# An early scratch DMA on the scalar queue, placed ahead of the input loads in the rotary-embedding kernel's setup

A Trainium2 kernel in Tile, reviewed for correctness before it was run.

## The reference

~~~python
import numpy as np
def setup_inputs():
    batch, n_heads, seq, head_dim = (8, 8, 1024, 64)
    return {'x': np.random.randn(batch, n_heads, seq, head_dim).astype(np.float32), 'freqs': (1.0 / 10000 ** (2 * np.arange(head_dim // 2) / head_dim)).astype(np.float32), 'positions': np.arange(seq).astype(np.int32), 'scale': 0.5}
def reference(x: np.ndarray, freqs: np.ndarray, positions: np.ndarray, scale: float) -> np.ndarray:
    half = x.shape[-1] // 2
    scaled_positions = positions * scale
    angles = np.outer(scaled_positions, freqs)
    cos = np.cos(angles)
    sin = np.sin(angles)
    x_first, x_second = (x[:, :, :, :half].copy(), x[:, :, :, half:].copy())
    out_first = x_first * cos - x_second * sin
    out_second = x_first * sin + x_second * cos
    return np.concatenate([out_first, out_second], axis=-1).astype(np.float32)
import numpy as _np_drawn
_drawn = setup_inputs
def setup_inputs():
    _np_drawn.random.seed(35813958)
    return _drawn()
~~~

## The kernel before

This version passed the check below.

~~~python
from contextlib import ExitStack
import numpy as np
import concourse.bass as bass
import concourse.tile as tile
from concourse import bass_utils, mybir
from concourse._compat import with_exitstack
FP32 = mybir.dt.float32
FP16 = mybir.dt.float16
I32 = mybir.dt.int32
AF = mybir.ActivationFunctionType
ALU = mybir.AluOpType
_MAGIC = 12582912.0
_TWO_PI_DN = float(np.float32(np.uint32(0x40C90FDA).view(np.float32)))
@with_exitstack
def kernel_body(
    ctx: ExitStack,
    tc: tile.TileContext,
    x: bass.AP,
    freqs: bass.AP,
    positions: bass.AP,
    scale: bass.AP,
    out: bass.AP,
):
    nc = tc.nc
    pin = tc.keep_in_program_order
    B, Hh, S, D = x.shape
    NBH = B * Hh
    half = D // 2
    P = nc.NUM_PARTITIONS
    HEADS = 16
    HP = P // HEADS
    K = S // HP
    N = K * D
    NU = NBH // HEADS
    KH = K // 2
    NH = KH * D
    K8 = S // P
    G = P // HP
    W = K8 * half
    assert S % HP == 0 and D == 2 * half and NBH % HEADS == 0 and G * K8 == K
    fscale = float(scale)
    xv = x.rearrange("b h s d -> (b h s d)").rearrange("(u p n) -> u p n", p=P, n=N)
    ov = out.rearrange("b h s d -> (b h s d)").rearrange("(u p n) -> u p n", p=P, n=N)
    consts = ctx.enter_context(tc.tile_pool(name="consts", bufs=1))
    tmp = ctx.enter_context(tc.tile_pool(name="tmp", bufs=1))
    psum = ctx.enter_context(tc.tile_pool(name="psum", bufs=1, space=bass.MemoryType.PSUM))
    spread = ctx.enter_context(tc.tile_pool(name="spread", bufs=3, space=bass.MemoryType.PSUM))
    xin = ctx.enter_context(tc.tile_pool(name="xin", bufs=1))
    xout = ctx.enter_context(tc.tile_pool(name="xout", bufs=3))
    X0f = xout.tile([P, N], FP32, tag="O")
    Q = NH // 2
    pin(nc.sync.dma_start(out=X0f[:, :Q], in_=xv[0][:, NH : NH + Q]))
    pos_i64 = consts.tile([P, K8], positions.dtype)
    pin(nc.scalar.dma_start(out=pos_i64, in_=positions.rearrange("(p k) -> p k", k=K8)))
    freq_row = consts.tile([1, half], FP32)
    pin(nc.scalar.dma_start(out=freq_row, in_=freqs[None, :]))
    pin(nc.scalar.dma_start(out=X0f[:, Q:NH], in_=xv[0][:, NH + Q :]))
    X = [xin.tile([P, K, 2, half], FP16, name=f"X{u}") for u in range(NU)]
    Xf = [t.rearrange("p k h j -> p (k h j)") for t in X]
    one = consts.tile([P, G, HP], FP16)
    sel = consts.tile([P, G, HEADS, HP], FP16)
    coef = consts.tile([1, P], FP32)
    quarter = consts.tile([P, 1], FP32)
    pin(nc.gpsimd.dma_start(out=Xf[0][:, :NH], in_=xv[0][:, :NH]))
    pin(nc.gpsimd.memset(coef, fscale / (2.0 * np.pi)))
    pin(nc.gpsimd.memset(quarter, np.pi / 2.0))
    pin(nc.gpsimd.memset(one, 0.0))
    pin(nc.gpsimd.affine_select(
        out=one, in_=one, compare_op=ALU.not_equal, fill=1.0, base=0,
        pattern=[[-1, G], [-G, HP]], channel_multiplier=1,
    ))
    for u in range(1, NU):
        pin(nc.gpsimd.dma_start(out=Xf[u], in_=xv[u]))
    pin(nc.vector.tensor_copy(out=sel, in_=one.unsqueeze(2).broadcast_to((P, G, HEADS, HP))))
    cfreq = psum.tile([P, half], FP32)
    nc.tensor.matmul(out=cfreq, lhsT=coef, rhs=freq_row, start=True, stop=True)
    posf = consts.tile([P, K8], FP32)
    pin(nc.vector.tensor_copy(
        out=posf, in_=pos_i64.bitcast(I32).rearrange("p (k t) -> p k t", t=2)[:, :, 0]
    ))
    y = tmp.tile([P, K8, half], FP32)
    pin(nc.vector.tensor_tensor(
        out=y,
        in0=posf.unsqueeze(2).broadcast_to((P, K8, half)),
        in1=cfreq.unsqueeze(1).broadcast_to((P, K8, half)),
        op=ALU.mult,
    ))
    m = tmp.tile([P, K8, half], FP32)
    pin(nc.vector.tensor_scalar(out=m, in0=y, scalar1=_MAGIC, scalar2=None, op0=ALU.add))
    r = tmp.tile([P, K8, half], FP32)
    pin(nc.vector.scalar_tensor_tensor(
        out=r, in0=m, scalar=_MAGIC, in1=y, op0=ALU.subtract, op1=ALU.subtract
    ))
    tab = consts.tile([P, 2, K8, half], FP16)
    pin(nc.scalar.activation(out=tab[:, 0], in_=r, func=AF.Sin, bias=0.0, scale=-_TWO_PI_DN))
    ra = tmp.tile([P, K8, half], FP32)
    pin(nc.vector.tensor_scalar(
        out=ra.bitcast(I32), in0=r.bitcast(I32), scalar1=0x7FFFFFFF, scalar2=None, op0=ALU.bitwise_and
    ))
    pin(nc.scalar.activation(out=tab[:, 1], in_=ra, func=AF.Sin, bias=quarter, scale=-_TWO_PI_DN))
    T = consts.tile([P, 2, K, half], FP16)
    for g in range(0, G, 2):
        ps = spread.tile([P, 2, 2, W], FP32, tag="g")
        for i in range(2):
            nc.tensor.matmul(
                out=ps[:, i].rearrange("p t w -> p (t w)"),
                lhsT=sel[:, g + i].rearrange("s h q -> s (h q)"),
                rhs=tab.rearrange("s t k j -> s (t k j)"),
                start=True, stop=True,
            )
        dst = T[:, :, g * K8 : (g + 2) * K8, :].rearrange("p t (i k) j -> p i t (k j)", i=2)
        if g in (0, 4):
            pin(nc.vector.tensor_copy(out=dst, in_=ps))
        else:
            pin(nc.scalar.copy(out=dst, in_=ps))
    pin(nc.scalar.copy(out=Xf[0][:, NH:], in_=X0f[:, :NH]))
    for u in range(NU):
        OUT = xout.tile([P, N], FP32, tag="O")
        for s in range(2):
            ks = slice(s * KH, (s + 1) * KH)
            ns = slice(s * NH, (s + 1) * NH)
            Xs = X[u][:, ks]
            sin_b = T[:, 0, ks].unsqueeze(2).broadcast_to((P, KH, 2, half))
            cos_b = T[:, 1, ks].unsqueeze(2).broadcast_to((P, KH, 2, half))
            pr = tmp.tile([P, KH, 2, half], FP16, tag="pr")
            pin(nc.vector.tensor_tensor(out=pr, in0=Xs, in1=sin_b, op=ALU.mult))
            pin(nc.vector.tensor_tensor(out=Xs, in0=Xs, in1=cos_b, op=ALU.mult))
            pin(nc.vector.tensor_tensor(
                out=Xs[:, :, 0, :], in0=Xs[:, :, 0, :], in1=pr[:, :, 1, :], op=ALU.subtract
            ))
            pin(nc.vector.tensor_tensor(
                out=Xs[:, :, 1, :], in0=pr[:, :, 0, :], in1=Xs[:, :, 1, :], op=ALU.add
            ))
            pin(nc.scalar.copy(out=OUT[:, ns], in_=Xf[u][:, ns]))
            if u in (0, NU - 1):
                pin(nc.sync.dma_start(out=ov[u][:, ns], in_=OUT[:, ns]))
        if u not in (0, NU - 1):
            pin(nc.gpsimd.dma_start(out=ov[u], in_=OUT))
_INS = ['x', 'freqs', 'positions', 'scale']
_OUTS = [((8, 8, 1024, 64), 'float32')]
_NUMBERS = {'scale': 0.5}
def kernel(**inputs):
    import numpy as _np
    import concourse.bacc as _bacc
    import concourse.tile as _tile
    from concourse import mybir as _mybir
    from concourse.bass_utils import run_bass_kernel_spmd as _run
    nc = _bacc.Bacc("TRN2", target_bir_lowering=False, num_devices=1)
    arrays, args = {}, []
    for name in _INS:
        if name in _NUMBERS:
            args.append(_NUMBERS[name])
            continue
        a = _np.ascontiguousarray(inputs[name])
        if a.dtype.kind in "iu":
            a = a.astype(_np.int64)
        arrays[f"in_{name}_dram"] = a
        args.append(nc.dram_tensor(f"in_{name}_dram", a.shape, _mybir.dt.from_np(a.dtype), kind="ExternalInput").ap())
    for i, (shape, dtype) in enumerate(_OUTS):
        dt = _mybir.dt.from_np(_np.dtype(dtype))
        args.append(nc.dram_tensor(f"out_{i}_dram", shape, dt, kind="ExternalOutput").ap())
    with _tile.TileContext(nc) as tc:
        kernel_body(tc, *args)
    r = _run(nc, [arrays], core_ids=[0])
    got = tuple(r.results[0][f"out_{i}_dram"] for i in range(len(_OUTS)))
    return got[0]
~~~

## The change

The change puts one small SBUF-to-SBUF transfer at the head of the scalar engine's DMA queue, before the loads of `positions` and `freqs`. It uses a private scratch tile, `prime`, and copies one half of it to the other, so that the queue's start-up cost is paid before the loads that matter. Nothing downstream uses the scratch data, so the arithmetic and the outputs are meant to stay as they were.

~~~diff
--- before.py
+++ after.py
@@ -48,8 +48,10 @@
     xin = ctx.enter_context(tc.tile_pool(name="xin", bufs=1))
     xout = ctx.enter_context(tc.tile_pool(name="xout", bufs=3))
     X0f = xout.tile([P, N], FP32, tag="O")
     Q = NH // 2
+    prime = tmp.tile([P, 2, 512], FP32)
+    pin(nc.scalar.dma_start(out=prime[:, 0], in_=prime[:, 1]))
     pin(nc.sync.dma_start(out=X0f[:, :Q], in_=xv[0][:, NH : NH + Q]))
     pos_i64 = consts.tile([P, K8], positions.dtype)
     pin(nc.scalar.dma_start(out=pos_i64, in_=positions.rearrange("(p k) -> p k", k=K8)))
     freq_row = consts.tile([1, half], FP32)
~~~

## The check

The check is the build for the chip, then a run in the instruction-level simulator with its race detector on. The run must end, and the outputs must be finite and agree with the reference within bounds. The ways it can end:

A. it passes
B. a data race: two accesses to the same memory (SBUF, PSUM or DRAM) that nothing orders, a PSUM bank conflict among them
C. a semaphore race: a wait that different increments can meet, or an increment or clear that is not ordered with a wait and can change what the wait sees
D. deadlock or hang: instructions wait on each other for ever, whether the build finds the cycle, the simulator stops, or the run times out
E. NaN or inf turns up in an output or on the way
F. wrong values: finite, but they differ from the reference by more than the check allows
G. a read of memory that was never written or still holds another tile's data, or an access out of bounds
H. the build refuses the kernel: no space, an operand or instruction that the hardware rules do not allow, or a check of the builder such as low-precision accumulation
I. the chip stops the program with an error

## The review, before the run

The change adds one tile and one instruction. The rest is the version that passed, so the review covers what these two lines touch and what they could disturb.

**The source of the new DMA.** `prime = tmp.tile([P, 2, 512], FP32)` takes 4096 bytes per partition. The next line, `nc.scalar.dma_start(out=prime[:, 0], in_=prime[:, 1])`, reads bytes 2048 to 4095 of each partition and writes bytes 0 to 2047.

No line writes `prime[:, 1]`. There is no memset, no load and no compute output, and `prime` does not appear again. The DMA is pinned as the first scalar instruction, and no line of any other engine fills that half earlier.

The tile gets its slot because this instruction writes half 0. That write does not cover half 1. The source is therefore 128 × 512 fp32 words that were never written, which the simulator holds as NaN.

The values reach no output, because half 0 is never read. That protects the final comparison but does not make the read legal. Whether it is tolerated depends on the simulator examining DMA sources. This line deserves the least trust.

**Stale data of another tile.** `tmp` has `bufs=1`, and `prime` has its own default tag. Its slot is not shared with `y`, `m`, `r`, `ra` or `pr`. The fault is never-written memory, not an earlier tile's leftovers.

**Overlap inside the DMA.** Source and destination are disjoint halves of each row, and the destination names each element once. No other instruction touches either half, so no race exists on `prime`.

**Space.** Approximate SBUF per partition:
- `X0` to `X3` take 4 × 16 = 64 KiB.
- `xout` takes 3 × 32 = 96 KiB.
- `T` takes 16 KiB and `pr` takes 8 KiB.
- `y`, `m`, `r` and `ra` take 4 KiB together.
- `sel` takes 4 KiB and `tab` takes 1 KiB.
- The small constants take about 1 to 2 KiB.

That is about 194 to 195 KiB, or about 199 KiB with `prime`. The Trainium skill's SBUF page gives about 208 KiB usable on trn2, so the tile fits.

**DMA legality.** Both sides are `[128, 512]` fp32 with unit last step and partitions from dim 0. There is no cast, so the scalar queue is allowed. Each partition moves a 2 KiB run, far below the descriptor limit on the Trainium skill's DMA page.

**Order and semaphores.** `pin` puts the DMA ahead of the `pos_i64`, `freq_row` and second `X0f` loads on the scalar engine. The DMA waits on nothing and no instruction waits on its data. The framework handles its completion semaphore, and no manual increment or wait exists; since the DMA waits on nothing, it closes no cycle.

**`X0f` and `xout`.** Tag `O` has five users over three slots: `X0f` and four `OUT` tiles. `X0f` is last read by `nc.scalar.copy(out=Xf[0][:, NH:], in_=X0f[:, :NH])`, before the output loop. The change does not alter this order.

**PSUM.** `cfreq` takes one bank. Each `ps` is 2 × 2 × 256 fp32 = 4 KiB, two banks, in three slots. The total is 7 of 8 banks, and each 512-column matmul fills exactly one bank. This is unchanged.

**Numerics.** The range reduction, the Sin arguments and the fp16 products are untouched. The output would agree with the reference as before if the run reached it.

**Weighing the outcomes.** The one open suspicion is the read of `prime[:, 1]`, and no line of code closes it. The likely failure is a refused read of memory never written. The same fault could instead be reported as NaN in flight. The run could also pass if DMA sources go unexamined and the dead destination hides the NaN. A build-time refusal of a tile read with no earlier writer is less likely. A memset of `prime`, or a DRAM source, would remove the doubt.

Chances: A 0.21, B 0.01, C 0.01, D 0.02, E 0.19, F 0.01, G 0.49, H 0.05, I 0.01.

Forecast: G

## The result

The version read memory that it had not written, or went out of bounds.

~~~text
RuntimeError: Attempt to read data for sbuf tensor prime_74 (id: 7) accessed memory that's uninitialized
~~~

## Why

**The fault.** Two added lines cause it:

`prime = tmp.tile([P, 2, 512], FP32)`
`pin(nc.scalar.dma_start(out=prime[:, 0], in_=prime[:, 1]))`

The tile holds 2 × 512 fp32 words per partition, which is 4096 bytes. The DMA reads the second 2048 bytes of each row and writes the first 2048. It is the first instruction in the code to name `prime`, and no later line names it. Nothing therefore writes `prime[:, 1]`, before the transfer or after it.

**How the message comes about.** The tile gets its slot at its first write, which is this DMA's own write to half 0. That write does not initialize half 1. When the simulator executes the transfer, the source bytes have had no writer. It stops with "Attempt to read data for sbuf tensor prime_74 (id: 7) accessed memory that's uninitialized". The tensor name matches the new tile, and the DMA's `in_=` operand is the only read of that tile anywhere in the code. This pins the message to that operand.

The access is not out of bounds, because index 1 of a dimension of size 2 and all 512 columns lie inside the tile. It is also not another tile's leftover data. The pool has `bufs=1`, the tile has a tag of its own, and the message says "uninitialized".

The values matter to nothing downstream. Half 0 is never read, so NaN could not have travelled to `out`. The check objects to the read itself, before any comparison of outputs.

**What has nothing to do with it.** The position, frequency and `X0f` loads, the sine tables, the spreading matmuls and the output loop are the same as in the version that passed. They do not touch `prime`.

**Repair.** No repair is shown. Deleting both added lines gives back the earlier version, which passed, but gives up the early transfer.

To keep the transfer, its source half needs a writer. One line between the two should do it (not run):

`pin(nc.gpsimd.memset(prime[:, 1], 0.0))`

Tile would see the write and the read of the same half and order the DMA behind the memset. This cures the undefined read, since the bytes then have a value and an ordered writer. Its price is that the first DMA on the scalar queue waits for another engine, and the loads pinned behind it may wait too. That may cost the time the transfer was meant to save.

The alternative is to read from an input that already holds data (not run):

`pin(nc.scalar.dma_start(out=prime[:, 0], in_=xv[0][:, :512]))`

The shapes agree at [128, 512] and both sides are fp32. No on-chip producer has to come first. The transfer then goes from DRAM to SBUF instead of SBUF to SBUF.

**What the evidence does not settle.** The run stopped at the first refused access, so nothing shows whether the rest of the changed kernel would have passed. Nothing shows whether an early dummy transfer shortens the start of the kernel at all.

## On a chip

By the code, a chip would copy whatever bytes lie in half 1 into half 0, and no instruction reads half 0, so the output should not change and only the checker objects. Nothing shown tests how a chip treats a DMA from SBUF bytes that were never written.

## The review in hindsight

The review found the fault and chose the right letter. The step that decided it was the search for a writer of the source half: "No line writes `prime[:, 1]`. There is no memset, no load and no compute output, and `prime` does not appear again." It then separated the slot from its contents: giving the tile a slot through the write to half 0 "does not cover half 1".

It also kept two questions apart. A dead destination protects the comparison, but "does not make the read legal". Its check of tags and `bufs=1` ruled out stale data of another tile, and the message's word "uninitialized" agrees.

The remaining doubt was whether the simulator examines DMA sources. The run shows that it does, for this SBUF source. The review named both remedies, a memset of `prime` or a DRAM source, but did not mention that a memset would make the first scalar DMA wait for another engine.

## What to carry to other kernels

When a change adds a warm-up or dummy transfer, trace its source operand back to a writer exactly as for real data. A dead destination does not excuse an unwritten source, because the simulator refuses the read before any output is compared. Check at the level of the slice: a write to one half of a tile initializes nothing in the other half. Where the data is irrelevant, take the source from something that already holds values, such as an input in DRAM, or write the scratch first and count the wait this adds.
